# A change to a kernel

A Trainium2 kernel in raw Bass. Each change is traced through the code before it is run; then its result is given, and at the end why.

## The inputs

From the reference program:

~~~python
D_MODEL = 1024
BATCH = 1
SEQ = 512
DEPTH = 1
GRID_W = 64
CTX_LEN = 256
N_MOD = 6
DIFF_HEADS = 4
DIFF_DH = 64
DIFF_VD = 2 * DIFF_DH
ATTN_WIDTH = DIFF_HEADS * DIFF_VD
HY_WIDTH = D_MODEL - ATTN_WIDTH
HY_ORDER = 2
HY_DIRS = 2
HY_EMB_DIM = 33
HY_BANDS = (HY_EMB_DIM - 1) // 2
HY_FILTER_ORDER = 64
HY_DECAY_TARGET = 1e-2
HY_FAST_DECAY_PCT = 0.3
HY_SLOW_DECAY_PCT = 1.5
Q_COLS = DIFF_HEADS * 2 * DIFF_DH
K_COLS = Q_COLS
V_COLS = ATTN_WIDTH
HY_COLS = (HY_ORDER + 1) * HY_WIDTH
IN_COLS = Q_COLS + K_COLS + V_COLS + HY_COLS
MIX_WIDTH = ATTN_WIDTH + HY_WIDTH
D_FF = 2816
SHORT_CONV = 3
ROPE_BASE = 10000.0
QBLOCK = 128
EPS = 1e-6
F32 = jnp.float32
MEM_LEN = 256
MIX_WIDTH_2 = D_MODEL
HGRN_WIDTH = MIX_WIDTH_2 // 2
MLSTM_WIDTH = MIX_WIDTH_2 - HGRN_WIDTH
HGRN_HEADS = 4
HGRN_HEAD_DIM = HGRN_WIDTH // HGRN_HEADS
MLSTM_HEADS = 4
MLSTM_HEAD_DIM = MLSTM_WIDTH // MLSTM_HEADS
CONV_WIDTH = 5
XATTN_HEADS = 4
XATTN_HEAD_DIM = D_MODEL // XATTN_HEADS
CHUNK = 64
def setup_inputs(seed=0):
    out = dict(first_inputs(seed))
    for name, value in second_inputs(seed + 1).items():
        if name != "x":
            out[name + "_2"] = value
    return out
def setup_inputs(seed=0):
    import zlib
    import numpy as np
    out = dict(_drawn_inputs(seed))
    spreads = {}
    factors = {'norm_mix': 8.0,
     'norm_ffn': 8.0,
     'lam_q1': 8.0,
     'lam_k1': 8.0,
     'lam_q2': 3.715,
     'lam_k2': 24.747,
     'subln': 8.0,
     'hy_conv_b': 8.0,
     'hy_freq': 8.0,
     'hy_norm': 8.0,
     'ffn_conv_b': 8.0,
     'norm_xattn_2': 8.0,
     'norm_mem_2': 7.825,
     'hgrn_norm_2': 2.779,
     'mlstm_conv_b_2': 8.0,
     'mlstm_norm_2': 3.15,
     'norm_mlp_2': 6.518}
    for name, (base, spread) in spreads.items():
        noise = np.random.default_rng([zlib.crc32(name.encode()), seed]).standard_normal(out[name].shape)
        drawn = base * np.exp(spread * noise) if base else spread * noise
        out[name] = __import__('jax').numpy.asarray(drawn.astype(out[name].dtype))
    for name, factor in factors.items():
        out[name] = (out[name] * factor).astype(out[name].dtype)
    return out
~~~

## The kernel

This version passes the check below. Parts that the changes do not touch are left out, as marked.

~~~python
import math
from contextlib import ExitStack
import concourse.bass as bass
from concourse import mybir
import numpy as np
F32 = mybir.dt.float32
I32 = mybir.dt.int32
ALU = mybir.AluOpType
ACT = mybir.ActivationFunctionType
AX = mybir.AxisListType.X
P = 128
D = 1024
# ... lines 13 to 35 left out
PARAMS = [("norm_mix", 8), ("norm_ffn", 8), ("final_norm", 8), ("b_mod", 48), ("subln", 1),
          ("hy_conv_w", 36), ("hy_conv_b", 12), ("hy_skip", 8), ("hy_norm", 4),
          ("ffn_conv_w", 66), ("ffn_conv_b", 22), ("hy_b", 3), ("hy_freq", 1), ("cc", 16),
# ... lines 39 to 41 left out
PCOL = {}
NPAR = 0
for _n, _w in PARAMS:
    PCOL[_n] = (NPAR, NPAR + _w)
# ... lines 46 to 232 left out
def transform_tables():
    def turns(a, b, parts):
        return math.pi * (np.outer(a, b) % (2 * parts)) / parts
# ... lines 236 to 247 left out
def two_blocks(nc, io, out_dram):
    tables = {n: nc.inline_tensor(v, name="table_" + n).ap() for n, v in transform_tables().items()}
    jobs = job_plan()
    slabs, slab_list = slab_plan()
    norms = norm_plan()
    split_no = split_plan(slab_list)
    operand_no = operand_plan()
    NJ = len(jobs)
    gate_rows = nc.dram_tensor("gate_rows", (2, 64, L), F32).ap()
    x_rest = nc.dram_tensor("x_rest", (P, KD, L), F32).ap()
    with ExitStack() as ctx:
        def sb(name, shape, dt=F32):
            return ctx.enter_context(nc.sbuf_tensor(name, shape, dt))
        sems = {}
        def sem(name):
            if name not in sems:
                sems[name] = ctx.enter_context(nc.semaphore(name))
            return sems[name]
        R32 = mybir.dt.float32r
        W = sb("weight_slots", [P, 2, 4096])
        W_lo = nc.alloc_sbuf_tensor_at("weight_slots_lo", [P, 2, 4096], R32, offset=nc.sbuf_base - 4 * 2 * 4096)
        TILES = 84
        arena = sb("arena", [P, TILES, 512])
        arena_at = nc.sbuf_base - 4 * TILES * 512
# ... lines 272 to 277 stand in the diff
        mod = sb("mod", [P, 48, 2])
        gain_x = sb("gain_x", [P, KD])
        gain_c = sb("gain_c", [P, KD])
        gain_f = sb("gain_f", [P, KD])
        gain_mix2 = sb("gain_mix2", [P, KD])
        subln = sb("subln_scaled", [P, 1])
        lam = sb("lam", [P, 4])
        stat = sb("softmax_stats", [P, 2, 16])
        refs = sb("hgrn_refs", [P, 4, 16])
        eps = sb("eps", [P, 1])
        neg_taps = sb("neg_taps", [P, NT])
        pool_note = sb("pool_note", [P, 1])
        mod_note = sb("mod_note", [P, 1])
        rstd = sb("rstd", [P, 512])
        PS = [ctx.enter_context(nc.psum_tensor(f"bank{b}", [P, 512], F32)) for b in range(8)]
        def tiles(a, n):
            return arena[:, a:a + n, :]
        def parts(name, a, n):
            return nc.alloc_sbuf_tensor_at(name, [P, n, 512], R32, offset=arena_at + 4 * 512 * a)[:]
        def tile(a):
            return arena[:, a, :]
        def words(a, n):
            k = -(-n // 512)
            return arena[:, a:a + k, :].rearrange("p a b -> p (a b)")[:, 0:n]
        def pc(name, i=0, n=1):
            a = PCOL[name][0] + i
            return par[:, a:a + n]
# ... lines 305 to 322 left out
        w4 = words(46, 2048)
# ... lines 324 to 329 left out
        posT, w123 = tile(60), tile(61)
# ... lines 331 to 335 left out
        sin_u, sin_n = tile(70), tile(71)
        hT = [tile(72), tile(73), tile(74)]
# ... lines 338 to 396 left out
        hm_lo, hm_hi = (parts(n, a, 4).rearrange("p a c -> p (a c)").rearrange("p (k t) -> p k t", k=KD)
                        for n, a in (("hm_lo", 20), ("hm_hi", 24)))
        vmem = words(32, 2 * D).rearrange("p (t e) -> p t e", t=2)
        qx = tiles(36, 8)
        xk_rows = words(58, 2 * D).rearrange("p (t e) -> p t e", t=2)
        pT = tiles(44, 2)
        pbuf = [tile(46), tile(47)]
        ao_lo, ao_hi = parts("ao_lo", 24, 8), parts("ao_hi", 16, 8)
        sq_lo, sq_hi = parts("sq_lo", 16, MH), parts("sq_hi", 32, MH)
        relu = [tile(a) for a in range(58, 62)]
        rsq = [tile(80), tile(81)]
        psum_full = sem("psum_full")
        psum_free = [sem(f"psum_free{b}") for b in range(8)]
        w_landed = [sem("w_landed0"), sem("w_landed1")]
        sq_ready, sq_used, sq_added = sem("sq_ready"), sem("sq_used"), sem("sq_added")
        rstd_ready, normed = sem("rstd_ready"), sem("normed")
        def full(eng, name):
            eng.wait_ge(psum_full, jobs[name] + 1)
            return PS[jobs[name] % 8]
        def done(eng, name):
            eng.wait_ge(psum_full, jobs[name] + 1)
        def free(ins, name):
            ins.then_inc(psum_free[jobs[name] % 8], 1)
        def evicted(eng, name):
# ... lines 421 to 428 stand in the diff
            words_ = FFH[n // 4] * 256 if kind == "down" else 4096
            s = slabs[kind, n][0] % 2
            return [(s, 0, words_ // 2), (s, words_ // 2, words_)]
        def landings(s):
            return 32 * sum(slab_list[t][:2] not in COLUMN_SLABS for t in range(s % 2, s + 1, 2))
        high_parts = {n: [parts(f"weights_hi_in2_{n}_{a}", a, 4) for a in homes] for n, homes in HIGH_HOMES.items()}
        def high_half(kind, n, i):
            if kind == "in2" and n in HIGH_HOMES:
                return high_parts[n][i].rearrange("p a c -> p (a c)")
            s, a, b = slab_halves(kind, n)[i]
            return high(kind, n)[:, a:b]
        def ring_columns(kind, n, m):
            s = slabs[kind, n][0] % 2
            w, lo, hi = (v.rearrange("p (k c) -> p k c", k=KD)[:, :, P * m:P * m + P]
                         for v in (W[:, s, :], W_lo[:, s, :], W_lo[:, 1 - s, :]))
            return w, hi, lo
        low_parts = {key: parts(f"weights_lo_{key[0]}_{key[1]}", a, 8).rearrange("p a c -> p (a c)") for key, a in LOW_TILES.items()}
        def low(kind, n):
            return low_parts[kind, n] if (kind, n) in LOW_TILES else W_lo[:, slabs[kind, n][0] % 2, :]
        def high(kind, n):
            if kind in W_hi_in:
                return W_hi_in[kind]
            return W_hi_in2[n % 2] if kind == "in2" else W_hi[:, slabs[kind, n][0] % 2, :]
        norm_acc = {"norm_ctx": 51, "norm_hy": 60, "norm_ffn": 80, "norm_mid": 80, "norm_mix2": 81, "norm_mem": 83, "norm_xa": 83, "norm_mlp": 83, "norm_fin": 83}
# ... lines 453 to 460 left out
        sq_count, c_ = [], {True: 0, False: 0}
        for name, k, n in sq_list:
            pooled = name in norm_acc
            if (0 if pooled else -1) < k < n - 1:
                c_[pooled] += 1
            sq_count.append(c_[pooled])
        def hgrn_steps():
            return [(hp, lev) for hp in range(2) for lev in [0] + LEVELS + [256, 512]]
        def far_buffers(lev):
            return [t[:, 0:1024] for t in ((Fc, Gc) if lev == 256 else (kf, kb))]
        def near_count(hp, lev):
            return len(LEVELS) * hp + LEVELS.index(lev) + 1
        def step_after(hp, lev):
            return None if lev in (0, 512) else (hp, 2 * lev)
        def step_last_job(hp, lev):
            return f"lv_{2 * hp + 1}_512_1" if lev == 512 else f"lv_{2 * hp + 1}_{lev}"
        block = ctx.enter_context(nc.Block())
        def rows(w, c0, n):
            return w[:, c0:c0 + n].rearrange("(k p) c -> p k c", p=P)
        @block.sync
        def _(sp):
            def load(dst, src, name):
                sp.dma_start(dst, src).then_inc(sem("ld_" + name), 16)
# ... lines 484 to 489 stand in the diff
                if s >= 2:
                    done(sp, slab_list[s - 2][2])
            def k8(s):
                return W[:, s % 2, :].rearrange("p (k c) -> p k c", k=KD)
            def put(s, dst, src):
                h = dst.shape[1] // 2
                for a, b in ((0, h), (h, dst.shape[1])):
                    sp.dma_start(dst[:, a:b], src[:, a:b]).then_inc(w_landed[s % 2], 16)
            def slab(kind, n, w, c0):
                s = slabs[kind, n][0]
                if slab_list[s - 2][:2] in LOW_TILES:
                    sp.wait_ge(w_lo, 2 * split_no[slab_list[s - 2][:2]] + 2)
                else:
# ... lines 503 to 509 stand in the diff
            load(Kdft, tables["dft_k"].rearrange("(t p) f -> p t f", p=P), "dft_k")
            slab("mod", 2, io["w_mod"], 1024)
            slab("mod", 3, io["w_mod"], 1536)
            load(lam_in, io["lam"].partition_broadcast(P).rearrange("p (a d) -> p a d", a=4), "lam")
            load(ctxT, io["ctxT"].rearrange("(k p) t -> p k t", p=P), "ctx")
            load(tiles(82, 2), io["rope"].rearrange("(a p) t -> p a t", p=P), "rope")
            slab("k", 0, io["w_in"], 512)
            slab("q", 0, io["w_in"], 0)
            slab("v", 0, io["w_in"], 1024)
            for n in range(2):
                slab("hy", n, io["w_in"], 1536 + 512 * n)
            for m in range(HC):
                done(sp, f"hy_{HC + m}")
                sp.dma_start(ring_columns("hy", 2, m)[0], rows(io["w_in"], 2560 + P * m, P)).then_inc(sem(f"ld_hy_columns{m}"), 16)
            for m in range(HC):
                done(sp, f"hy_{2 * HC + m}")
                sp.dma_start(ring_columns("mod", 8, m)[0], rows(io["w_mod"], 4096 + P * m, P)).then_inc(sem("ld_mod_columns"), 16)
            load(Zdft, tables["dft_z"].rearrange("(t p) f -> p t f", p=P), "dft_z")
            for n in range(9, 12):
                slab("mod", n, io["w_mod"], 512 * n)
            done(sp, f"wt_{HEADS - 1}_{NT - 1}_1")
            load(Bdft, tables["idft_y"].rearrange("(f p) t -> p f t", p=P), "idft")
            for n in range(2):
                slab("out", n, io["w_out"], 512 * n)
# ... lines 534 to 597 left out
            load(xb, x_rest, "x_back")
# ... lines 599 to 620 left out
        def _(pe):
# ... lines 622 to 631 left out
            def end(ins):
                ins.then_inc(psum_full, 1)
                nxt[0] += 1
# ... lines 635 to 681 left out
            def split_product(name, w, m, op, x2, width=L, order=range(KD)):
                ps = begin(name)
                c = slice(P * m, P * m + P)
# ... lines 685 to 711 left out
            def modulation(s):
# ... lines 713 to 720 left out
                for k in range(KD):
                    g = 32 * (k % 4)
                    ins = mm(ps[g:g + 32, :], silu[:, k, :], w[:, k, :], start=k < 4, stop=k >= KD - 4, tile_position=(0, g))
                end(ins)
            def modulation_columns(s):
                ps = begin(f"modc_{s}")
                if s in SUMMED_MODS:
                    pe.wait_ge(sem("mod_summed"), s - SUMMED_MODS[0] + 1)
                    for m in range(4):
                        ins = mm(ps[:, 2 * m:2 * m + 1], mod_acc[s % 2][:, P * m:P * m + P], ones[:, 0:1], start=True, stop=True)
                else:
                    if s == 0:
                        pe.wait_ge(sem("pick_ready"), 1)
                    evicted(pe, f"mod_{s}")
                    for m in range(4):
                        ins = mm(ps[:, 2 * m:2 * m + 2], mod_row[s % 2][:, P * m:P * m + P], pick[:], start=True, stop=True)
                end(ins)
            def input_squares(k0, k1):
                ps = open_bank("norm_x") if k1 < KD else begin("norm_x")
                for k in range(k0, k1):
                    i = sq_at["norm_x", k]
                    pe.wait_ge(sq_ready, i + 1)
                    ins = mm(ps[:], ones[:], sq[i % 2], start=k == 0, stop=k == KD - 1)
                    if k < KD - 1:
                        ins.then_inc(sq_used, 1)
                if k1 == KD:
# ... lines 747 to 772 stand in the diff
                modulation(2 * o + 1)
            loaded(pe, "dft_k")
            for n, (o, c, m) in enumerate(SPECTRA):
                pe.wait_ge(sem("filter_ready"), NT * (o + 1))
                src = (Psum_f if c == "re" else Diff_f)[o]
                f0 = (256 if c == "im" else 0) + P * m
                for parity in range(2):
                    ps = begin(f"K{'EO'[parity]}{c}_{o}_{m}")
                    for t in range(2):
                        ins = mm(ps[:], Kdft[:, 2 * parity + t, f0:f0 + P], src[:, 2 * parity + t, :], start=t == 0, stop=t == 1)
                    end(ins)
                if n == 0:
                    modulation_columns(2)
                    modulation_columns(3)
            norm_sum("norm_ctx", CTX)
            first_products("k", "hx1", (hx1_hi, hx1_lo))
            def token_product(name, t, op, hi, lo, w):
                ps = begin(name)
                c = slice(P * t, P * t + P)
                for k in range(KD):
                    operand(op, k)
                    ins = mm3(ps[:], hi[:, k, c], lo[:, k, c], w[0][:, k, :], w[1][:, k, :], k == 0, k == KD - 1)
                end(ins)
            w = split_slab("k", 0)
# ... lines 797 to 885 left out
            for o in range(2):
# ... lines 887 to 897 left out
                loaded(pe, "dft_z")
# ... lines 899 to 909 left out
                loaded(pe, "idft")
# ... lines 911 to 975 left out
            cols = [slice(P * m, P * m + P) for m in range(HC)]
# ... lines 977 to 1053 left out
            def projection(n, kind, m):
# ... lines 1055 to 1065 left out
                t = slice(P * m, P * m + P)
# ... lines 1067 to 1179 left out
            for n in range(XH * NT + 2):
# ... lines 1181 to 1192 left out
                for m, k0, k1 in XQ_PARTS.get(n, ()):
                    ps = begin(f"xq_{4 + m}") if k1 == KD else open_bank(f"xq_{4 + m}")
                    c = slice(P * m, P * m + P)
# ... lines 1196 to 1200 left out
                for m, k0, k1 in XO_PARTS.get(n, ()):
                    w = split_half("xo", 0)
                    ps = begin(f"out3a_{m}") if k1 == KD // 2 else open_bank(f"out3a_{m}")
                    c = slice(P * m, P * m + P)
# ... lines 1205 to 1237 left out
            def mlp_part(first, q):
                for n in range(4):
# ... lines 1240 to 1252 left out
                    for m, j in enumerate(js):
                        c = slice(P * m, P * m + P)
# ... lines 1255 to 1267 left out
        def _(act):
            A = nc.scalar.activation
            def copy(out, name, src):
                full(act, name)
                free(A(out, src, ACT.Copy), name)
            def log_exp_tables():
                act.preload_act_table_set("natural_log_exp_and_others")
            def split_w(kind, n, halves=(0, 1)):
# ... lines 1276 to 1279 left out
                for i in halves:
# ... lines 1281 to 1304 left out
                dst = tile(norm_acc[name]) if name in norm_acc and k == 0 else sq[i % 2]
                A(dst[:, 0:width], src, ACT.Square, **({} if scale is None else {"scale": scale})).then_inc(sq_ready, 1)
            def norm_squares(name, src, width=L, before=None):
                at = norm_names.index(name)
                if at and name in norm_acc:
                    done(act, norm_names[at - 1])
                for k in range(norms[name][1]):
                    if before:
                        before(k)
                    square_tile(name, k, src(k), width)
            def norm_factor(name, width=L, features=D):
                first = norms[name][0]
                ps = full(act, name)
                if first:
                    act.wait_ge(normed, first)
                free(A(rstd[:, 0:width], ps[:, 0:width], ACT.Ln, scale=1.0 / features, bias=eps[:]), name)
                evicted(act, name)
                A(rstd[:, 0:width], rstd[:, 0:width], ACT.Exp, scale=-0.5).then_inc(rstd_ready, 1)
            def norm_stat(name, src, width=L, features=D, before=None):
                norm_squares(name, src, width, before)
                norm_factor(name, width, features)
            loaded(act, "par")
            act.wait_ge(sem("ones_ready"), 1)
            act.wait_ge(sem("silu_zero"), 1)
# ... lines 1329 to 1335 stand in the diff
                    for k in range(4 * n, 4 * n + 4):
                        square_tile("norm_x", k, xin[:, k, :], L)
            def mod_rows_out(s):
                if s in (2, 3, 8, 9):
                    done(act, f"modc_{s - 2}")
                copy(mod_row[s % 2], f"mod_{s}", PS[jobs[f"mod_{s}"] % 8][:])
            log_exp_tables()
            loaded(act, "delta")
            loaded(act, "neg_taps")
            def decays(o):
                for i in range(8 * o, 8 * o + 8):
                    if i == 2:
                        norm_factor("norm_x")
                    t, d = i // 2 % 4, i % 2
                    if i >= 2:
                        evicted(act, f"h4_{(i - 2) // 8}_{(i - 2) // 2 % 4}_{d}")
                    A(dec[i % 2], delta[:, 512 * (2 * o + d):512 * (2 * o + d) + 512], ACT.Exp,
                      scale=neg_taps[:, t:t + 1]).then_inc(sem("dec_ready"), 1)
            def spectrum_out(o, c, m):
                dst = (Kre if c == "re" else Kim)[o]
                copy(dst[:, m, :], f"KE{c}_{o}_{m}", PS[jobs[f"KE{c}_{o}_{m}"] % 8][:])
            decays(0)
            for s in (0, 1):
                mod_rows_out(s)
# ... lines 1360 to 1375 left out
            loaded(act, "ctx")
# ... lines 1377 to 1383 left out
            def heads_out(c, n):
                for m in range(HEADS):
# ... lines 1386 to 1388 left out
                    free(A(raw[:, m, :], ps[:], ACT.Copy), f"{c}_{m}")
# ... lines 1390 to 1400 left out
            def hyena_mid(m):
                ps = full(act, f"hy_{m}")
                A(u[:, m, :], ps[:], ACT.Identity, scale=pc("hy_conv_w", 12 + m), bias=pc("hy_conv_b", m)).then_inc(sem("hy_mid"), 1)
# ... lines 1404 to 1482 left out
            def gelu_tiles(half, i, u_, following):
# ... lines 1484 to 1493 left out
                for n in (2 * u_, 2 * u_ + 1):
# ... lines 1495 to 1500 left out
                    def w(name, c):
                        a = PCOL[name][0] + c + t0 + n
                        return par[:, bass.ds(a + 4 * i, 1)] if dyn else par[:, a + 4 * i:a + 4 * i + 1]
# ... lines 1504 to 1529 left out
            for k in range(KD):
# ... lines 1531 to 1534 left out
                square_tile("norm_mix2", k, x[:, k, :], scale=pc("final_norm", k))
# ... lines 1536 to 1541 left out
            free(A(r_mid, ps[:], ACT.Ln, scale=1.0 / D, bias=eps[:]), "norm_mid")
# ... lines 1543 to 1553 left out
            A(zg, zg, ACT.Identity, bias=pc("gate_b"))
            for m in range(HC):
                evicted(act, f"hq_{m}")
                q = q2[:, 512 * m:512 * m + 512]
                A(q, q, ACT.Silu, bias=pc("b_in_2", m))
            log_exp_tables()
            steps = hgrn_steps()
            def own_keys(hp):
# ... lines 1562 to 1565 left out
                c = slice(1024 * hp, 1024 * hp + 1024)
                for dst, src in zip(AB[0], (kf, kb)):
                    A(dst, src[:, c], ACT.Exp).then_inc(sem("own_keys"), 1)
            for d, kind in enumerate(("ff", "fb")):
                for m in range(HC):
# ... lines 1571 to 1574 left out
                    A(zbuf[n % 2], ps[:], ACT.Identity, bias=pc("b_in_2", 4 + n)).then_inc(sem("z_ready"), 1)
                    A(ebuf[n % 2], ps[:], ACT.Abs, bias=pc("b_in_2", 4 + n)).then_inc(psum_free[jobs[f"{kind}_{m}"] % 8], 1)
# ... lines 1577 to 1587 left out
            def far_out(h):
# ... lines 1589 to 1595 left out
                free(A(s[:, :, 512:640], pv[:, 1], ACT.Copy), name)
                for g in range(2):
# ... lines 1598 to 1600 left out
                    free(A(sv[:, 2 * g:2 * g + 2, 256 * (1 - g):256 * (1 - g) + 256], ps[:].rearrange("p (j t) -> p j t", j=2),
# ... lines 1602 to 1643 left out
            def projection_out(n, kind, m):
                if kind in ("hi", "mv"):
                    return
                b = pc("b_in_2", 4 * COLUMNS[kind] + m)
                ps = full(act, f"{kind}_{m}")
                if kind in ("hg", "mo"):
                    if kind == "mo":
                        act.wait_ge(sem("conv_done"), HC + m + 1)
                    free(A(mix2[:, m + 4 * (kind == "mo"), :], ps[:], ACT.Identity, bias=b), f"{kind}_{m}")
                else:
                    raw_ = mk if kind == "mq" else mk_raw
                    free(A(raw_[:, m, :], ps[:], ACT.Identity, bias=b), f"{kind}_{m}")
                if kind in ("mq", "mk"):
# ... lines 1657 to 1660 left out
                    A(o[:, m, :], raw_[:, m, :], ACT.Identity, scale=pc("mlstm_conv_w_2", 16 + c0 + m),
                      bias=pc("mlstm_conv_b_2", c0 + m)).then_inc(sem("conv_mid"), 1)
# ... lines 1663 to 1725 left out
            free(A(acol[:, 0:256], ps[:, 0:256], ACT.Copy), "acol")
            evicted(act, "acol")
            A(acol[:, 256:512], acol[:, 0:256], ACT.Copy, scale=-1.0).then_inc(sem("acol_minus"), 1)
            def decay(h, d, c):
# ... lines 1730 to 1744 left out
                for n, j in enumerate(order):
                    b = slice(P * j, P * j + P)
# ... lines 1747 to 1753 left out
                if h == 0:
                    free(ins, name)
# ... lines 1756 to 1804 left out
            loaded(act, "mem")
# ... lines 1806 to 1861 left out
            def high_mlp(k):
                A(mlp_hi[:, k, :], xb[:, k, :], ACT.Copy, scale=pc("norm_mlp_2", k)).then_inc(x_hi, 1)
# ... lines 1864 to 1891 left out
        def _(dve):
            V = nc.vector
            links = [0]
            def link(ins):
                links[0] += 1
                ins.then_inc(sem("dve_step"), 1)
                dve.wait_ge(sem("dve_step"), links[0])
# ... lines 1899 to 1903 left out
                for k in range(n):
                    if before:
                        before(k)
                    V.scalar_tensor_tensor(dst(k), src(k), gain(k), rstd[:, 0:width], ALU.mult, ALU.mult).then_inc(normed, 1)
            def split_w(kind, n, halves=(0, 1)):
                no = split_no[kind, n]
                for i in halves:
                    s, a, b = slab_halves(kind, n)[i]
                    dve.wait_ge(w_hi, 2 * no + i + 1)
                    V.tensor_tensor(low(kind, n)[:, a:b], W[:, s, a:b], high_half(kind, n, i).bitcast(F32), ALU.subtract).then_inc(w_lo, 1)
            def split_columns(n, m):
                dve.wait_ge(sem("columns_hi"), HC * (n - RING) + m + 1)
                w, hi, lo = ring_columns("in2", n, m)
                V.tensor_tensor(lo, w, hi.bitcast(F32), ALU.subtract).then_inc(sem("columns_lo"), 1)
            def split_x(name, k, lo, value, hi, shift=None):
                dve.wait_ge(x_hi, operand_no[name, k] + 1)
                if shift is None:
                    ins = V.tensor_tensor(lo, value, hi.bitcast(F32), ALU.subtract)
                else:
                    ins = V.scalar_tensor_tensor(lo, value, shift, hi.bitcast(F32), ALU.add, ALU.subtract)
                return ins.then_inc(x_lo, 1)
            loaded(dve, "par")
            TWO_PI = 2 * math.pi
            c1 = float(np.float32(6.28125))
# ... lines 1928 to 1946 stand in the diff
                evicted(dve, f"KE{c}_{o}_{m}")
                ps = full(dve, name)
                if c == "re":
                    V.tensor_tensor(k[:, 2 + m, :], k[:, m, :], ps[:], ALU.subtract)
                else:
                    V.tensor_tensor(k[:, 2 + m, :], ps[:], k[:, m, :], ALU.subtract)
                free(V.tensor_tensor(k[:, m, :], k[:, m, :], ps[:], ALU.add), name)
            def mod_column(s):
                ps = full(dve, f"modc_{s}")
                n = 2 if s < 4 else 1
                b = pc("b_mod", 4 * s, 4).unsqueeze(2).to_broadcast([P, 4, n])
                free(V.tensor_tensor(mod[:, 4 * s:4 * s + 4, 0:n], ps[:, 0:8].rearrange("p (m c) -> p m c", c=2)[:, :, 0:n], b, ALU.add), f"modc_{s}")
            def mod_products(s, rows_):
                acc = mod_acc[s % 2]
                for k in rows_:
                    i = KD * (s - SUMMED_MODS[0]) + k
                    dve.wait_ge(sem(f"ld_mod_row{i % 4}"), 16 * (i // 4 + 1))
                    row = mod_ring[i % 4]
                    g = silu[:, k, 0:1]
                    if k == 0:
                        done(dve, f"modc_{s - 2}")
                        V.tensor_scalar(acc, row, g, None, ALU.mult).then_inc(sem("mod_added"), 1)
                    else:
                        dve.wait_ge(sem("mod_added"), i)
# ... lines 1971 to 1976 left out
            for n in range(3):
                sine_argument(n)
                if n == 0:
                    loaded(dve, "con")
                    V.tensor_reduce(pick[:], ident.rearrange("p (j r) -> p r j", r=32)[:, 0:2, :], AX, ALU.add).then_inc(sem("pick_ready"), 1)
            for o in range(2):
                for t in range(NT):
# ... lines 1984 to 1996 left out
                    link(V.tensor_tensor(pd, pf, hb, ALU.subtract))
# ... lines 1998 to 2001 left out
            loaded(dve, "lam")
# ... lines 2003 to 2010 left out
            link(V.scalar_tensor_tensor(gain_x[:], mod[:, 8:16, 0], 1.0, pc("norm_mix", 0, 8), ALU.add, ALU.mult))
            link(V.scalar_tensor_tensor(gain_c[:], mod[:, 8:16, 1], 1.0, pc("norm_mix", 0, 8), ALU.add, ALU.mult))
# ... lines 2013 to 2030 left out
            link(V.tensor_tensor(lam[:, 3:4], lam[:, 1:2], lam[:, 0:1], ALU.subtract))
            link(V.tensor_scalar(lam[:, 2:3], lam[:, 3:4], -LAM_INIT, None, ALU.add))
            link(V.tensor_scalar(subln[:], pc("subln"), 1.0 - LAM_INIT, None, ALU.mult))
            loaded(dve, "rope")
            split_w("q", 0)
            def rope(c, dst, n):
                for m in range(HEADS):
# ... lines 2038 to 2043 left out
                    free(V.tensor_tensor(b_, ps[:], sin, ALU.mult), f"{c}rot_{m}")
# ... lines 2045 to 2060 left out
            def hyena_taps(m):
                dve.wait_ge(sem("hy_mid"), m + 1)
                ps = full(dve, f"hy_{m}")
                w = [pc("hy_conv_w", 12 * i + m) for i in (0, 2)]
                link(V.scalar_tensor_tensor(u[:, m, 1:L], ps[:, 0:L - 1], w[0], u[:, m, 1:L], ALU.mult, ALU.add))
                free(V.scalar_tensor_tensor(u[:, m, 0:L - 1], ps[:, 1:L], w[1], u[:, m, 0:L - 1], ALU.mult, ALU.add), f"hy_{m}")
# ... lines 2067 to 2098 left out
            for n in range(HEADS * NT):
# ... lines 2100 to 2104 left out
                for columns_ in HY_SPLITS.get(n, ()):
                    dve.wait_ge(sem("hy_columns_hi"), HC * (columns_[0] - 1) + columns_[1] + 1)
                    w, hi, lo = ring_columns("hy", *columns_)
                    V.tensor_tensor(lo, w, hi.bitcast(F32), ALU.subtract).then_inc(sem("hy_columns_lo"), 1)
# ... lines 2109 to 2117 left out
            def fold(o, c):
# ... lines 2119 to 2123 left out
                V.tensor_tensor(folded[:, c, 1, :], z[:, 0:256], z[:, 511:255:-1], ALU.subtract).then_inc(sem("fold_done"), 1)
# ... lines 2125 to 2129 left out
            for o in range(2):
                if o:
                    done(dve, "y_0_3")
                for m in range(HC):
# ... lines 2134 to 2139 left out
                    free(V.tensor_tensor(Y[:, 4 + m, :], zr[:], Kim[o][:, m, :], ALU.mult), re)
                    zi = full(dve, im)
                    V.tensor_tensor(ta, zi[:], Kim[o][:, m, :], ALU.mult).then_inc(sem("spec"), 1)
                    free(V.tensor_tensor(tb, zi[:], Kre[o][:, m, :], ALU.mult), im)
                    if (o, m) == (0, 1):
                        head_norm(HEADS - 1)
                    if m == HC - 1:
                        dve.wait_ge(sem("spec"), 2 * (HC * o + m + 1))
                        V.tensor_tensor(Y[:, m, :], Y[:, m, :], ta, ALU.subtract).then_inc(sem("y_last"), 1)
# ... lines 2149 to 2154 left out
                for c in range(HC):
                    name = f"y_{o}_{c}"
                    ps = full(dve, name)
                    z, skip = u[:, c, :], pc("hy_skip", HC * o + c)
# ... lines 2159 to 2162 left out
                    free(V.tensor_tensor(left, left, ps[:, 256:512], ALU.subtract), name)
# ... lines 2164 to 2168 left out
            normalise("norm_hy", lambda k: u[:, k, :], lambda k: pc("hy_norm", k), lambda k: mix[:, 4 + k, :])
# ... lines 2170 to 2173 left out
            loaded(dve, "x2")
            for m in range(KD):
                ps = full(dve, f"out_{m}")
                free(V.scalar_tensor_tensor(x[:, m, :], ps[:], mod[:, 16 + m, 0:1], x[:, m, :], ALU.mult, ALU.add), f"out_{m}")
                if m % 4 == 0:
                    split_w(*(("out", 1) if m == 0 else ("up", 0)))
            link(V.scalar_tensor_tensor(gain_f[:], mod[:, 32:40, 0], 1.0, pc("norm_ffn", 0, 8), ALU.add, ALU.mult))
            V.tensor_tensor(gain_mix2[:], pc("final_norm", 0, KD), pc("norm_mix_2", 0, KD), ALU.mult).then_inc(sem("gain_mix2"), 1)
# ... lines 2182 to 2184 left out
            def gate_tiles(half, i, u_, following):
# ... lines 2186 to 2188 left out
                if following is None:
                    s, no = slabs["up", n0][0] + u_ + 1, split_no["up", n0] + u_ + 1
                    for e, (a_, b_) in enumerate(((0, 2048), (2048, 4096))):
                        dve.wait_ge(w_hi, 2 * no + e + 1 + 4 * i)
                        V.tensor_tensor(W_lo[:, s % 2, a_:b_], W[:, s % 2, a_:b_], W_hi[:, s % 2, a_:b_].bitcast(F32),
                                        ALU.subtract).then_inc(w_lo, 1)
                else:
                    split_w(*following)
                for n in (2 * u_, 2 * u_ + 1):
                    ja = j0 + 2 * n
                    jb = ja + 1
                    def w(c):
                        a_ = PCOL["ffn_conv_w"][0] + c + t0 + n
                        return par[:, bass.ds(a_ + 4 * i, 1)] if dyn else par[:, a_ + 4 * i:a_ + 4 * i + 1]
# ... lines 2203 to 2210 left out
                for n in (2 * u_, 2 * u_ + 1):
# ... lines 2212 to 2215 left out
                    V.tensor_tensor(lo, f, hi.bitcast(F32), ALU.subtract).then_inc(sem("ff_lo"), 1)
            def gained_low(k):
                dve.wait_ge(x_hi, operand_no["xg", k] + 1)
                V.scalar_tensor_tensor(xg_lo[k], x[:, k, :], gain_mix2[:, k:k + 1], xg_hi[:, k, :].bitcast(F32),
                                       ALU.mult, ALU.subtract).then_inc(x_lo, 1)
            def half_out(kind, half, gain, after):
                for m in range(KD):
# ... lines 2223 to 2227 left out
                    free(V.scalar_tensor_tensor(x[:, m, :], ps[:], g, x[:, m, :], ALU.mult, ALU.add), f"{kind}_{n}")
# ... lines 2229 to 2232 left out
                    if half and m == 1:
                        dve.wait_ge(sem("wgate_hi"), 1)
                        V.tensor_tensor(wgate_lo, wgate, wgate_hi.bitcast(F32), ALU.subtract).then_inc(sem("wgate_lo"), 1)
# ... lines 2236 to 2257 left out
            free(V.tensor_tensor(r_mix, r_mix, r_mid, ALU.mult), "norm_mix2")
# ... lines 2259 to 2266 left out
            for name, dst in [("gates", zg)] + [(f"hq_{m}", q2[:, 512 * m:512 * m + 512]) for m in range(HC)]:
                ps = full(dve, name)
                free(V.tensor_tensor(dst, ps[:], rstd[:], ALU.mult), name)
            dve.wait_ge(normed, sum(norms["norm_mix2"]))
            def own_keys(hp):
                c = slice(1024 * hp, 1024 * hp + 1024)
# ... lines 2273 to 2275 left out
                link(V.tensor_tensor(kf[:, c], Fc[:, c], kf[:, c], ALU.subtract))
# ... lines 2277 to 2279 left out
            for d, (lf, kk, C) in enumerate(((lff, kf, Fc), (lfb, kb, Gc))):
                for m in range(HC):
                    n = HC * d + m
                    c = slice(512 * m, 512 * m + 512)
                    dve.wait_ge(sem("z_ready"), n + 1)
                    dve.wait_ge(sem("fe"), 2 * n + 2)
                    link(V.scalar_tensor_tensor(lf[:, c], zbuf[n % 2], 0.0, ebuf[n % 2], ALU.min, ALU.subtract))
                    V.tensor_tensor(kk[:, c], lf[:, c], zbuf[n % 2], ALU.subtract)
                    ins = V.tensor_tensor_scan(C[:, c], reset, lf[:, c], 0.0, ALU.mult, ALU.add)
                    if d:
                        link(ins)
                        link(V.tensor_copy(refs[:, 1, NT * m:NT * m + NT], C[:, c].rearrange("p (j t) -> p j t", t=P)[:, :, P - 1]))
                        ins = V.tensor_tensor(C[:, c], C[:, c], lf[:, c], ALU.subtract)
# ... lines 2293 to 2297 left out
                    if n in MID_TILES:
                        for k in MID_TILES[n]:
                            V.scalar_tensor_tensor(x[:, k, :], x[:, k, :], pc("final_norm", k), r_mid, ALU.mult, ALU.mult).then_inc(normed, 1)
# ... lines 2301 to 2319 left out
            def exponents(hp, lev):
# ... lines 2321 to 2327 left out
                V.tensor_tensor(Al, ref(Fc, 0, hp, lev), Fl, ALU.subtract)
                V.tensor_tensor(Ar, Gr, ref(Gc, 1, hp, lev), ALU.subtract).then_inc(sem("EA_ready"), 1)
                V.tensor_tensor(Bl, ref(Gc, 1, hp, lev), Gl, ALU.subtract)
                V.tensor_tensor(Br, Fr, ref(Fc, 0, hp, lev), ALU.subtract).then_inc(sem("EB_ready"), 1)
# ... lines 2332 to 2343 left out
            def near_out(hp, lev):
                for e in range(2):
# ... lines 2346 to 2350 left out
                    if lev == 0:
                        if hp:
                            done(dve, f"ho_{h - 2}")
                        free(V.tensor_copy(o, d_), name)
                    else:
# ... lines 2356 to 2358 left out
                        free(V.copy_predicated(o, mk_, d_), name)
            groups = [[(hp, lev)] for hp in range(2) for lev in [0] + LEVELS]
            groups = groups[:8] + [[(0, 256), (0, 512)]] + groups[8:] + [[(1, 256), (1, 512)]]
            def projection_out(kind, m):
                if kind in ("hi", "mv"):
                    o, b = (Vh, hrow) if kind == "hi" else (Vm, mrow)
                    ps = full(dve, f"{kind}_{m}")
                    free(V.tensor_tensor(o[:, m, :], ps[:], b, ALU.add), f"{kind}_{m}")
            def convolution(kind, m):
                r_, o, c0 = (mk, mq, 0) if kind == "mq" else (mk_raw, mk, HC)
                w = [pc("mlstm_conv_w_2", 8 * i + c0 + m) for i in range(5)]
# ... lines 2370 to 2377 left out
            def head_normed(h):
                rstd_is(f"norm_ho_{h}")
                b = ho_buf[h % 2]
                V.scalar_tensor_tensor(b, b, pc("hgrn_norm_2", h), rstd[:], ALU.mult, ALU.mult).then_inc(normed, 1)
# ... lines 2382 to 2400 left out
            for n, kind in enumerate(PROJECTIONS):
                for m in range(HC):
                    if (n, m) == (0, 0):
                        loaded(dve, "masks")
                        link(V.tensor_copy(masks[:], masks_f))
                        loaded(dve, "bias_rows")
# ... lines 2407 to 2438 left out
            link(V.scalar_tensor_tensor(m_lf[0:64, :], m_lf[0:64, :], 0.0, m_e[0:64, :], ALU.min, ALU.subtract))
            one = ones[:, 0:1]
            done(dve, "lv_3_512_1")
            def scans(out, src, op):
                for d in range(2):
                    r = slice(32 * d, 32 * d + 32)
# ... lines 2445 to 2449 left out
            V.tensor_tensor(m_a[0:64, :], m_ig[0:64, :], m_F[0:64, :], ALU.subtract).then_inc(sem("gate_a"), 1)
# ... lines 2451 to 2460 left out
            def head_scores(h, d, c):
                if h:
                    done(dve, f"den_{h - 1}_{c}")
                for n, j in enumerate(range(NT) if d == 0 else range(NT - 1, -1, -1)):
# ... lines 2465 to 2475 left out
                    else:
                        if n == 0:
                            dve.wait_ge(sem("S_ready"), NT * (h + 1))
                        free(ins, f"g_{h}_{j}")
            def head_limit(h, d):
# ... lines 2481 to 2483 left out
                free(V.tensor_tensor(m_den[d], den[:], m_den[d], ALU.max), f"den_{h}_{'fb'[d]}")
            def head_sum(h, d):
# ... lines 2486 to 2488 left out
                free(V.tensor_tensor(m_t if d else m_h[h % 2], num[:], m_den[d], ALU.mult), f"num_{h}_{c}")
            def lstm_out(h):
                rstd_is(f"norm_mo_{h}")
                r_ = m_h[h % 2]
                link(V.scalar_tensor_tensor(r_, r_, pc("mlstm_norm_2", h), rstd[:], ALU.mult, ALU.mult))
# ... lines 2494 to 2534 left out
            def residual(kind, tiles_):
                for m in tiles_:
                    ps = full(dve, f"{kind}_{m}")
                    free(V.tensor_tensor(xb[:, m, :], ps[:], xb[:, m, :], ALU.add), f"{kind}_{m}")
            loaded(dve, "x_back")
# ... lines 2540 to 2542 left out
            normalise("norm_mem", lambda k: memT[:, k, :], lambda k: pc("norm_mem_2", k), lambda k: hm[:, k, :], MEM)
# ... lines 2544 to 2552 left out
            normalise("norm_xa", lambda k: xb[:, k, :], lambda k: pc("norm_xattn_2", k), lambda k: xq_in[:, k, :])
# ... lines 2554 to 2560 left out
            def heads_low(h):
                for e in range(2):
# ... lines 2563 to 2565 left out
                    free(V.tensor_tensor(ao_lo[:, k, :], ps[:], ao_hi[:, k, :].bitcast(F32), ALU.subtract), f"xo_{h}_{e}")
# ... lines 2567 to 2589 left out
            def low_mlp(ks):
                for k in ks:
                    evicted(dve, f"out3_{k}")
                    dve.wait_ge(x_hi, operand_no["mlp", k] + 1)
                    V.scalar_tensor_tensor(xn_lo[:, k, :], xb[:, k, :], pc("norm_mlp_2", k), mlp_hi[:, k, :].bitcast(F32),
                                           ALU.mult, ALU.subtract).then_inc(x_lo, 1)
# ... lines 2596 to 2608 left out
            def mlp_part(q, last):
                for n in range(4):
# ... lines 2611 to 2613 left out
                    if not (last and n == 3):
                        s = s0 + n + 1
                        for e, (a, b) in enumerate(((0, 2048), (2048, 4096))):
                            dve.wait_ge(w_hi, 2 * (w0 + n + 1) + e + 1 + 8 * q)
                            V.tensor_tensor(W_lo[:, s % 2, a:b], W[:, s % 2, a:b], W_hi[:, s % 2, a:b].bitcast(F32),
                                            ALU.subtract).then_inc(w_lo, 1)
                    if n < 2:
                        for m in range(4 * n, 4 * n + 4):
# ... lines 2622 to 2628 left out
                            V.tensor_tensor(sq_lo[:, m, :], rsq[m % 2], sq_hi[:, m, :].bitcast(F32), ALU.subtract).then_inc(sem("sq_lo"), 1)
# ... lines 2630 to 2641 left out
            normalise("norm_fin", lambda k: xb[:, k, :], lambda k: pc("norm_final_2", k), lambda k: hx[:, k, :])
        @block.gpsimd
        def _(pool):
# ... lines 2645 to 2647 left out
            def load(dst, src, name):
                pool.dma_start(dst, src).then_inc(sem("ld_" + name), 16)
# ... lines 2650 to 2667 left out
            def spectrum_sums(o):
                for m in range(HC - 1):
                    ta, tb = hyt[m % 2]
                    pool.wait_ge(sem("spec"), 2 * (HC * o + m + 1))
                    G.tensor_tensor(Y[:, m, :], Y[:, m, :], ta, ALU.subtract).then_inc(sem("y_added"), 1)
# ... lines 2673 to 2677 left out
            def split_half(kind, n, e):
                s, a, b = slab_halves(kind, n)[e]
                pool.wait_ge(w_hi, 2 * split_no[kind, n] + e + 1)
                G.tensor_tensor(W_lo[:, s, a:b], W[:, s, a:b], W_hi[:, s, a:b].bitcast(F32), ALU.subtract).then_inc(w_lo, 1)
# ... lines 2682 to 2684 left out
            load(x, io["xT"].rearrange("(k p) t -> p k t", p=P), "x2")
# ... lines 2686 to 2699 left out
            load(masks_f, io["masks"].rearrange("p (n t) -> p n t", t=P), "masks")
            done(pool, "fb_3")
            load(tiles(82, 2), io["bias_rows"].partition_broadcast(P).rearrange("p (a t) -> p a t", a=2), "bias_rows")
            done(pool, "ho_3")
            load(tri, io["tri"].rearrange("p (d t) -> p d t", d=2), "tri")
            loaded(pool, "tri")
# ... lines 2706 to 2717 left out
            load(memT, io["memT"].rearrange("(k p) t -> p k t", p=P), "mem")
# ... lines 2719 to 2724 left out
def shape_constants():
    f32 = np.float32
    con = np.zeros((P, NCON), f32)
    con[:, slice(*CCOL["ident"])] = np.eye(P)
# ... lines 2729 to 2732 left out
    con[:, slice(*CCOL["swap"])] = swap
# ... lines 2734 to 2736 left out
    con[:, slice(*CCOL["neg_t"])] = -times.reshape(NT, P).T
# ... lines 2738 to 2747 left out
    w = (f32(2.0 * math.pi) * np.arange(L, dtype=f32)[:, None] / f32(L)).astype(f32)
# ... lines 2749 to 2754 left out
    arg = 2 * math.pi * (np.outer(k, k) % (2 * L)) / (2 * L)
# ... lines 2756 to 2765 left out
def kernel(**inputs):
# ... lines 2767 to 2769 left out
    par = np.zeros((P, NPAR), np.float32)
    def put(name, cols, rows=P):
        lo, hi = PCOL[name]
        par[:rows, lo:hi] = cols
# ... lines 2774 to 2777 left out
    put("hy_b", np.stack([a["hy_b1"][0], a["hy_b2"][0], a["hy_b3"][0]], 1), 64)
    put("hy_freq", a["hy_freq"].reshape(64, 1), 64)
# ... lines 2780 to 2782 left out
    lo = PCOL["gate_b"][0]
    for g in range(4):
        par[32 * g:32 * g + 4, lo] = b_in[4608 + 4 * g:4612 + 4 * g]
    w123 = np.zeros((64, 192), np.float32)
    w123[:33, 0:64] = a["hy_w1"][0]
    w123[:, 64:128] = a["hy_w2"][0]
    w123[:, 128:192] = a["hy_w3"][0]
    arrays = {
        "params": par, "xT": a["x"][0].T, "ctxT": a["ctx"][0].T, "memT": a["mem_2"][0].T,
        "hy_w123": w123, "hy_w4": a["hy_w4"][0],
# ... lines 2793 to 2800 left out
    io = {n: nc.dram_tensor("in_" + n, v.shape, mybir.dt.from_np(v.dtype), kind="ExternalInput").ap() for n, v in arrays.items()}
# ... lines 2802 to 2805 left out
~~~

## The check

Each version is built for the chip and then run in the instruction-level simulator with its race detector on. The run must end, and the outputs must be finite and agree with the reference within bounds. A version can fail by a data race, a semaphore race, a deadlock, NaN or inf, wrong values, a read of memory that it has not written, or a refusal by the build. The simulator fills memory that was never written with NaN and refuses most reads of bytes that still belong to an earlier tile.

## Change 1, to the kernel above

~~~diff
--- before.py
+++ after.py
@@ -272,6 +272,7 @@
         par = sb("params", [P, NPAR])
         con = sb("consts", [P, NCON])
         ones = sb("ones", [P, P])
+        hy_par = sb("hy_par", [P, 4])
         silu = sb("silu_c", [P, KD, 32])
         masks = nc.alloc_sbuf_tensor_at("level_masks", [P, len(LEVELS), P], mybir.dt.uint8, offset=nc.sbuf_base - 4 * 32 * KD)
         pick = sb("pick_rows", [P, 2])
@@ -421,8 +422,8 @@
             eng.wait_ge(psum_free[jobs[name] % 8], jobs[name] // 8 + 1)
         def conditions(s):
             return 2 if s < 4 else 1
-        def loaded(eng, name):
-            eng.wait_ge(sem("ld_" + name), 16)
+        def loaded(eng, name, parts_=1):
+            eng.wait_ge(sem("ld_" + name), 16 * parts_)
         w_hi, w_lo = sem("w_hi"), sem("w_lo")
         x_hi, x_lo = sem("x_hi"), sem("x_lo")
         def slab_halves(kind, n):
@@ -484,6 +485,10 @@
             load(par[:], io["params"], "par")
             load(tile(60)[0:33, :], io["pos"], "pos")
             load(w123[0:64, 0:192], io["hy_w123"], "w123")
+            hy_cols = io["params"][0:64, PCOL["hy_b"][0]:PCOL["hy_freq"][1]]
+            for e in range(2):
+                load(hy_par[64 * e:64 * e + 64, :], hy_cols, "hy_par")
+            load(w123[64:128, 0:192], io["hy_w123"], "w123")
             load(con[:], io["consts"], "con")
             load(neg_taps[:], tables["neg_taps"], "neg_taps")
             def slot_free(s):
@@ -503,7 +508,8 @@
                     slot_free(s)
                 put(s, k8(s), rows(w, c0, 512))
             load(xin, io["xT"].rearrange("(k p) t -> p k t", p=P), "x")
-            load(w4[0:64, :], io["hy_w4"], "w4")
+            for e in range(2):
+                load(w4[64 * e:64 * e + 64, :], io["hy_w4"], "w4")
             load(delta, io["delta"].partition_broadcast(P), "delta")
             slab("mod", 0, io["w_mod"], 0)
             slab("mod", 1, io["w_mod"], 512)
@@ -747,26 +753,34 @@
                     end(ins)
             pe.wait_ge(sem("ones_ready"), 1)
             loaded(pe, "pos")
-            loaded(pe, "w123")
+            loaded(pe, "w123", 2)
             ps = begin("h1")
-            end(mm(ps[0:64, :], w123[0:33, 0:64], posT[0:33, :].rearrange("p (i e) -> p e i", e=2), start=True, stop=True))
+            halves = [slice(64 * e, 64 * e + 64) for e in range(2)]
+            for e in range(2):
+                ins = mm(ps[halves[e], 0:256], w123[0:33, 0:64], posT[0:33, :].rearrange("p (i e) -> p e i", e=2)[:, e, :],
+                         start=True, stop=True, tile_position=(0, 64 * e))
+            end(ins)
             for n in (1, 2):
                 pe.wait_ge(sem("sin_done"), n)
                 ps = begin(f"h{n + 1}")
-                end(mm(ps[0:64, :], w123[0:64, 64 * n:64 * n + 64], hT[n - 1][0:64, :], start=True, stop=True))
+                for e in range(2):
+                    ins = mm(ps[halves[e], 0:256], w123[halves[e], 64 * n:64 * n + 64], hT[n - 1][halves[e], 0:256],
+                             start=True, stop=True, tile_position=(64 * e, 64 * e))
+                end(ins)
                 if n == 1:
                     input_squares(0, KD // 2)
             input_squares(KD // 2, KD)
             pe.wait_ge(sem("sin_done"), 3)
-            loaded(pe, "w4")
+            loaded(pe, "w4", 2)
             for o in range(2):
                 for t in range(NT):
                     if (o, t) == (1, 2):
                         modulation_columns(0)
                     for d in range(2):
                         ps = begin(f"h4_{o}_{t}_{d}")
-                        end(mm(ps[:], hT[2][0:64, P * t:P * t + P], w4[0:64, 512 * (2 * o + d):512 * (2 * o + d) + 512],
-                               start=True, stop=True))
+                        e = t // 2
+                        end(mm(ps[:], hT[2][halves[e], P * (t % 2):P * (t % 2) + P],
+                               w4[halves[e], 512 * (2 * o + d):512 * (2 * o + d) + 512], start=True, stop=True))
                 if o == 1:
                     modulation_columns(1)
                 modulation(2 * o)
@@ -1329,7 +1343,7 @@
             A(silu[:, :, 0:2], pc("cc", 0, 16).rearrange("p (k c) -> p k c", c=2), ACT.Silu).then_inc(sem("silu_ready"), 1)
             for n in range(3):
                 act.wait_ge(sem("sin_arg"), n + 1)
-                A(hT[n][0:64, :], sin_u[0:64, :], ACT.Sin).then_inc(sem("sin_done"), 1)
+                A(hT[n][:, 0:256], sin_u[:, 0:256], ACT.Sin).then_inc(sem("sin_done"), 1)
                 if n == 0:
                     loaded(act, "x")
                 if n < 2:
@@ -1928,19 +1942,19 @@
             c2 = float(np.float32(TWO_PI - c1))
             c3 = float(np.float32(TWO_PI - c1 - c2))
             MAGIC = 1.5 * 2.0 ** 23
-            a = PCOL["hy_b"][0]
-            fq = pc("hy_freq")[0:64]
+            fq = hy_par[:, 3:4]
+            loaded(dve, "hy_par", 2)
             def sine_argument(n):
                 ps = full(dve, f"h{n + 1}")
-                free(V.tensor_scalar(sin_u[0:64, :], ps[0:64, :], par[0:64, a + n:a + n + 1], fq, ALU.add, ALU.mult), f"h{n + 1}")
+                free(V.tensor_scalar(sin_u[:, 0:256], ps[:, 0:256], hy_par[:, n:n + 1], fq, ALU.add, ALU.mult), f"h{n + 1}")
                 evicted(dve, f"h{n + 1}")
-                link(V.tensor_scalar(sin_n[0:64, :], sin_u[0:64, :], 1.0 / TWO_PI, None, ALU.mult))
-                link(V.tensor_scalar(sin_n[0:64, :], sin_n[0:64, :], MAGIC, None, ALU.add))
-                link(V.tensor_scalar(sin_n[0:64, :], sin_n[0:64, :], MAGIC, None, ALU.subtract))
+                link(V.tensor_scalar(sin_n[:, 0:256], sin_u[:, 0:256], 1.0 / TWO_PI, None, ALU.mult))
+                link(V.tensor_scalar(sin_n[:, 0:256], sin_n[:, 0:256], MAGIC, None, ALU.add))
+                link(V.tensor_scalar(sin_n[:, 0:256], sin_n[:, 0:256], MAGIC, None, ALU.subtract))
                 for c in (c1, c2, c3):
-                    link(V.scalar_tensor_tensor(sin_u[0:64, :], sin_n[0:64, :], -c, sin_u[0:64, :], ALU.mult, ALU.add))
+                    link(V.scalar_tensor_tensor(sin_u[:, 0:256], sin_n[:, 0:256], -c, sin_u[:, 0:256], ALU.mult, ALU.add))
                 pi = float(np.nextafter(np.float32(math.pi), np.float32(0)))
-                V.tensor_scalar(sin_u[0:64, :], sin_u[0:64, :], pi, -pi, ALU.min, ALU.max).then_inc(sem("sin_arg"), 1)
+                V.tensor_scalar(sin_u[:, 0:256], sin_u[:, 0:256], pi, -pi, ALU.min, ALU.max).then_inc(sem("sin_arg"), 1)
             def spectrum_pair(o, c, m):
                 name = f"KO{c}_{o}_{m}"
                 k = (Kre if c == "re" else Kim)[o]
~~~

### Trace

1. The hunks in order.
   - Allocation: `hy_par` [128, 4] fp32 is added between `ones` and `silu`.
   - `loaded` gains `parts_`, so it waits for 16 * parts_.
   - sync, first hunk: two DMAs fill `hy_par` halves on `ld_hy_par`, and a second w123 copy goes to partitions 64..127 on `ld_w123`.
   - sync, second hunk: w4 is loaded twice, on `ld_w4`.
   - tensor: h1, h2 and h3 become two matmuls each, at partition halves with 256 columns. h4 reads half e = t // 2. The waits on w123 and w4 become 32.
   - scalar: Sin runs over [128, 256].
   - vector: `sine_argument` runs over [128, 256], with scalars from `hy_par` and a wait on `ld_hy_par` ≥ 32.

2. Does the new allocation move an alias? `masks` is placed at `nc.sbuf_base - 4 * 32 * KD`, evaluated right after `silu`, which has 8*32*4 = 1024 bytes per partition. `hy_par` comes before `silu`, so `masks` still starts where `silu` starts. `arena_at` and the `W_lo` offset are taken earlier. The growth is 16 bytes a partition plus any padding. NCON and part of PARAMS are left out, so no total can be formed.

3. Do the `hy_par` columns hold the right values? PARAMS lists `("hy_b", 3), ("hy_freq", 1)` next to each other, so `PCOL["hy_b"][0]:PCOL["hy_freq"][1]` is 4 columns. The source is [64, 4] and each destination is `hy_par[64e:64e+64, :]`, [64, 4]. Column n is bias n and column 3 is the frequency, matching `hy_par[:, n:n+1]` and `fq = hy_par[:, 3:4]`. The host puts both into rows 0..63, so each half gets a full copy. Two fp32 pointer scalars share a dtype, as the instruction needs.

4. Can a wait pass on a partial landing? Each of the three semaphores receives 16 + 16 = 32, and the waits are `loaded(pe, "w123", 2)`, `loaded(pe, "w4", 2)` and `loaded(dve, "hy_par", 2)`, each for 32. The Trainium skill's DMA page warns that two DMAs in flight on one semaphore can satisfy an intermediate count early. Here 32 is the whole total, so every engine share of both has landed. No printed third load uses these names, and no printed wait for 16 on them remains.

5. Layer h1. Formerly the moving operand was "p e i" of shape [33, 2, 256]: output columns 0..255 were even times and 256..511 odd times. Now e = 0 writes `ps[0:64, 0:256]` from even times and e = 1 writes `ps[64:128, 0:256]` from odd times. The rhs `[:, e, :]` is 256 elements at step 2. Both use w123 rows 0..32 and posT rows 0..32, which start at partition 0 and agree with `tile_position=(0, 64 * e)`. The output start of 0 or 64 agrees with the column part.

6. Both matmuls have start=True in one bank. Does the second clear the first? By the skill's PSUM page, the cleared zero region is the bank times the quadrants written: quadrants 0-1 for e = 0 and 2-3 for e = 1. They are disjoint, and neither accumulates later. The first result survives.

7. Layers h2 and h3. For n = 1: lhsT `w123[0:64, 64:128]` with `hT[0][0:64, 0:256]` at (0, 0), then `w123[64:128, 64:128]` with `hT[0][64:128, 0:256]` at (64, 64). Start partitions match on both axes, K = 64, M = 64, N = 256. The w123 upper half has all 192 columns from the second load, so n = 2 reading 128..191 is also covered.

8. These two are different row tiles writing one bank. Is that a PSUM collision? The outputs lie in partitions 0..63 and 64..127, so no partition or quadrant is shared. The skill describes each bank in each partition as a separate RAM, and its measured row-tile collision is within one bank × quadrant. The AWS sentence is broader: it says different row tiles may not access one bank at the same time. Yet it also lets different column tiles share a bank, and this diagonal pair is both. A detector keyed on bank and row tile alone would object; one keyed on quadrant would not. This remains the chief risk.

9. Is the single increment in `end(ins)` enough for two matmuls? Matmuls complete in program order even across tiles, and `end` attaches to the last one. `psum_full` still rises by one per job, so job numbers and bank numbers are unchanged.

10. Vector chain. `full(dve, "h1")` precedes the read of `ps[:, 0:256]`, where all 128 partitions are written. `free` then `evicted` order the first result before `sin_n`. Each subsequent op goes through `link`, which increments and waits on `dve_step`. The final clamp increments `sin_arg`. All columns read, 0..255, are written just before. `hy_par` is waited for before the first call.

11. Scalar: after `sin_arg` ≥ n+1, Sin writes `hT[n][:, 0:256]` and increments `sin_done`. PE waits `sin_done` ≥ n before h{n+1}. Can the next `sine_argument` overwrite sin_u during Sin? It needs h{n+2} full, which follows `sin_done`. That reuse is ordered.

12. h4 mapping. t = 0: e = 0, columns 0..127. t = 1: e = 0, 128..255. t = 2: e = 1, 0..127, formerly columns 256..383. t = 3: e = 1, 128..255. `w4[halves[e], ...]` has the same contents in both halves, so the products equal the old ones. The column slice 512*(2o+d) reaches 2048, the width of w4.

13. h4 gives no tile_position while lhsT and rhs start at partition 64 for t ≥ 2. Row position 64 with K = 64 and output start 0 is a legal tile, (64, 0). Whether `mm` or the builder derives it from the operands is in left-out lines; both operands agree on partition 64, so a derived position is consistent. Consecutive h4 jobs, t = 1 to t = 2, go to different banks, so at that step row tiles 0 and 64 do not write one bank together.

14. New bytes in the upper partitions: tile 61 columns 0..191, tiles 46..49, 70, 71 and 72..74, rows 64..127. Those buffers are named as whole tiles, and any neighbour using only the upper half would sit in left-out lines. Later reuse of w4's tiles had to wait for the h4 jobs already, and the new reads end with those same jobs. sin_u and hT occupy fewer columns than before.

15. Weighing: layout, counts and orders are consistent. The riskiest new access is the diagonal pair in one bank in h2 and h3, closed by the disjoint output slices `ps[halves[e], 0:256]` in separate quadrants; next is the underived row position in h4. Neither leads to a demonstrated failure, so the forecast is that the version passes.

Verdict before the run: it passes the check (chance of passing: 80 in 100).

### Result

The version passed the check. It also gave the right result on a Trainium2 chip.

## Why change 1 passed

A near version failed with a semaphore race:

~~~text
SemaphoreRace: PE (I-462) waits for semaphore $122 ld_w123 >= 16, which can be met by SP (I-109) (incremented it to 16) and also by SP (I-112) (incremented it to 32): on hardware the wait may pass after either.
~~~

From that version to this one:

~~~diff
--- before.py
+++ after.py
@@ -423,6 +423,6 @@
         def conditions(s):
             return 2 if s < 4 else 1
-        def loaded(eng, name):
-            eng.wait_ge(sem("ld_" + name), 16)
+        def loaded(eng, name, parts_=1):
+            eng.wait_ge(sem("ld_" + name), 16 * parts_)
         w_hi, w_lo = sem("w_hi"), sem("w_lo")
         x_hi, x_lo = sem("x_hi"), sem("x_lo")
@@ -754,5 +754,5 @@
             pe.wait_ge(sem("ones_ready"), 1)
             loaded(pe, "pos")
-            loaded(pe, "w123")
+            loaded(pe, "w123", 2)
             ps = begin("h1")
             halves = [slice(64 * e, 64 * e + 64) for e in range(2)]
@@ -772,5 +772,5 @@
             input_squares(KD // 2, KD)
             pe.wait_ge(sem("sin_done"), 3)
-            loaded(pe, "w4")
+            loaded(pe, "w4", 2)
             for o in range(2):
                 for t in range(NT):
@@ -1944,5 +1944,5 @@
             MAGIC = 1.5 * 2.0 ** 23
             fq = hy_par[:, 3:4]
-            loaded(dve, "hy_par")
+            loaded(dve, "hy_par", 2)
             def sine_argument(n):
                 ps = full(dve, f"h{n + 1}")
~~~

The change puts two DMAs on each of three semaphores, a second copy for w123 and for w4 and two for the new `hy_par`: `ld_w123`, `ld_w4` and `ld_hy_par` now end at 16 + 16 = 32. The place that could most easily break is the wait. `eng.wait_ge(sem("ld_" + name), 16 * parts_)` with `loaded(pe, "w123", 2)`, `loaded(pe, "w4", 2)` and `loaded(dve, "hy_par", 2)` asks for 32, the full total, so no single DMA and no mixture of early engine shares can meet it.

The near version kept `loaded(pe, "w123")`, a wait for 16. Its message names exactly that: PE (I-462) waits for `ld_w123 >= 16`, which SP (I-109) meets by reaching 16 and SP (I-112) by reaching 32. The same wait for 16 stood for `ld_w4` and `ld_hy_par`; the message reports only the first.

The rule comes from both the message and the Trainium skill's DMA page: two DMAs in flight on one semaphore can fill an intermediate count with shares of either, so only the full count shows that both landed. In the near version `w123[64:128]` or `w123[0:64]` could be read before it landed; on a chip that is likely stale data, not run.

The trace in hindsight. The forecast was right. Step 4 decided it: 16 + 16 = 32 on each of three semaphores and waits for 32, the fault of the near version. Steps 6 and 8 closed the shared bank by disjoint quadrants. The result settles step 8's doubt for these shapes: the diagonal pair passed in the simulator and gave the right result on a chip. It also settles step 13's doubt that h4, without a printed `tile_position`, would get a legal tile. Step 10 is false in "Each subsequent op goes through `link`": the `tensor_scalar` with `free` is ordered by `evicted`, which the step does say, but the last clamp has only `.then_inc(sem("sin_arg"), 1)`. Steps 13 and 14 rested partly on left-out lines: `mm`, the begin order and the tile neighbours.

To carry over. When one load is split into several DMAs on the same semaphore, and the increments that a wait does not count are ordered neither after that wait nor after the increments it counts, check that the wait asks for the sum of all their increments, since a smaller count can be met by either DMA.
